# A change to a kernel

A Trainium2 kernel in raw Bass. Each change is traced through the code before it is run; then its result is given, and at the end why.

## The inputs

From the reference program:

~~~python
D_MODEL = 2048
BATCH = 1
SEQ = 256
DEPTH = 1
N_HEADS_ATTN = 8
HEAD_DIM = 128
N_IDX_HEADS = 16
IDX_DIM = 64
TOPK_MAX = 256
Q_BLOCK = 128
N_RET_HEADS = 8
RET_QK_DIM = 128
RET_V_DIM = 256
RET_CHUNK = 128
N_MEM = 256
N_MEM_HEADS = 4
MEM_HEAD_DIM = 256
D_FF = -(-8 * D_MODEL // (3 * 256)) * 256
ROPE_THETA = 10000.0
EPS = 1e-6
N_BRANCHES = 3
A_WIDTH = N_HEADS_ATTN * HEAD_DIM
IDX_Q_WIDTH = N_IDX_HEADS * IDX_DIM
RET_QK_WIDTH = N_RET_HEADS * RET_QK_DIM
RET_V_WIDTH = N_RET_HEADS * RET_V_DIM
MEM_WIDTH = N_MEM_HEADS * MEM_HEAD_DIM
COL_SIZES = (A_WIDTH, A_WIDTH, A_WIDTH, IDX_Q_WIDTH, IDX_DIM, N_IDX_HEADS,
             RET_QK_WIDTH, RET_QK_WIDTH, RET_V_WIDTH, RET_V_WIDTH, MEM_WIDTH, N_BRANCHES * D_MODEL)
COL_SPLITS = tuple(sum(COL_SIZES[:i + 1]) for i in range(len(COL_SIZES) - 1))
IN_COLS = sum(COL_SIZES)
DEPTH_2 = 2
N_A = DEPTH_2 // 2
N_B = DEPTH_2 - N_A
SSM_WIDTH = D_MODEL
SSM_GROUP = 16
SSM_GROUPS = SSM_WIDTH // SSM_GROUP
N_KV = 4
def setup_inputs(seed=0):
    out = dict(first_inputs(seed))
    for name, value in second_inputs(seed + 1).items():
        if name != "x":
            out[name + "_2"] = value
    return out
def setup_inputs(seed=0):
    import zlib
    import numpy as np
    out = dict(_drawn_inputs(seed))
    spreads = {}
    factors = {'g_mem': 6.442,
     'norm_g_2': 8.0,
     'mod_b_2': 8.0,
     'ssm_lam_re_2': 64.0,
     'ssm_lam_im_2': 3.712,
     'ssm_log_step_2': 4.01,
     'ssm_b_re_2': 5.117,
     'ssm_b_im_2': 4.981,
     'ssm_c_re_2': 5.218,
     'ssm_c_im_2': 5.082,
     'ssm_w_glu_2': 3.71,
     'ssm_b_glu_2': 8.0,
     'kv_norm_g_2': 8.0,
     'kv_mod_b_2': 8.0,
     'cmp_pe_2': 8.0,
     'cmp_w1_2': 2.725,
     'cmp_b1_2': 34.723,
     'cmp_b2_2': 64.0,
     'final_norm_g_2': 8.162}
    for name, (base, spread) in spreads.items():
        noise = np.random.default_rng([zlib.crc32(name.encode()), seed]).standard_normal(out[name].shape)
        drawn = base * np.exp(spread * noise) if base else spread * noise
        out[name] = __import__('jax').numpy.asarray(drawn.astype(out[name].dtype))
    for name, factor in factors.items():
        out[name] = (out[name] * factor).astype(out[name].dtype)
    return out
~~~

## The kernel

This version passes the check below. Parts that the changes do not touch are left out, as marked.

~~~python
from contextlib import ExitStack
import concourse.bass as bass
import numpy as np
from concourse import mybir
F32 = mybir.dt.float32
F32R = mybir.dt.float32r
I32 = mybir.dt.int32
ALU = mybir.AluOpType
ACT = mybir.ActivationFunctionType
AX = mybir.AxisListType.X
P = 128
S = 256
D = 2048
TT = S // P
KT = D // P
# ... lines 16 to 29 left out
RING, UNIT = 4, 2048
HALF = UNIT // 2
LEAD = 2
CHUNK = 512
# ... lines 34 to 40 stand in the diff
PHASES = [
    ("mk", 8, 4), ("mv", 8, 4), ("mq", 8, 4), ("ik", 1, 1), ("iq", 8, 4), ("rq", 8, 4), ("rk", 8, 4), ("rv", 16, 8),
    ("aq", 8, 4), ("ak", 8, 4), ("av", 8, 4), ("rg", 16, 8), ("mix", 80, 48), ("wo", 16, 8),
    ("ff0", 2 * FF_PARTS[0], FF_PARTS[0]), ("fo0", FF_PARTS[0], 8), ("ff1", 2 * FF_PARTS[1], FF_PARTS[1]),
# ... lines 45 to 47 left out
def with_mods(units, pieces):
    out, per = [], -(-len(units) // len(pieces))
    for n, piece in enumerate(pieces):
        part, done = units[n * per:(n + 1) * per], 0
        for j, unit in enumerate(part):
            want = min(KT, (j + 1) * KT // (len(part) - 4))
# ... lines 54 to 56 left out
ORDER, B0, NB = [], {}, {}
# ... lines 58 to 74 left out
    B0[_name], NB[_name] = BANKS, _banks
# ... lines 76 to 91 left out
CONSTS_MADE = 6
# ... lines 93 to 113 left out
def spread(phase, tasks=()):
    out, done = [], 0
    units = segment(phase)
    n = sum(x[0] == "unit" for x in units)
    for step in units:
        out += [step]
        if step[0] == "unit":
            want = -(-len(tasks) * (step[2] + 1) // n)
            out += tasks[done:want]
            done = want
            for due in DUE_TURNS:
                due[0] -= 1
            while DUE_TURNS and DUE_TURNS[0][0] == 0:
                out += [DUE_TURNS.pop(0)[1]]
        elif step[2] == KT - 1:
            DUE_TURNS.append([2, ("mod_sum", step[1])])
            DUE_TURNS.append([3, ("mod_turn", step[1])])
    return out
def with_ropes(steps):
    out, due = [], []
    for s in steps:
        out += [s]
        if s[0] == "unit":
            out += due
            due = [("rope", s[1], s[2] // 2)] if s[2] % 2 or s[1] == "ik" else []
    return out + due
def mixer_steps():
    att = heads_in_turn("att", N_ATT)
# ... lines 142 to 150 stand in the diff
    return s + spread("rg", att)
def turned(kind, *js):
    return [("turn_" + kind, j) for j in js]
# ... lines 154 to 158 left out
def nsa_steps():
    s = [("norm", "x3", j) for j in range(KT // 2)] + spread("kvt")
    s += [("cmp_hidden", 0), ("cmp_hidden", 1)]
    s += spread("kvn", [("hn", 0), ("hn", 1), ("cmp_out", 0), ("hn", 2), ("hn", 3), ("cmp_out", 1)])
    s += spread("nq", [("few_cut", "ngate"), ("ngate", 0), ("ngate_back", 0)])
# ... lines 164 to 231 left out
ENDS = {"wo": 1, "fo1": 2, "so": 3, "no": 4}
# ... lines 233 to 243 left out
class Steps:
# ... lines 245 to 249 left out
    def wait(self):
        self.eng.wait_ge(self.sem, self.n if self.i is None else self.i * self.stride + self.n)
# ... lines 252 to 256 left out
def program(nc, A, out, x_kept):
    with ExitStack() as ctx:
# ... lines 259 to 275 left out
        work = sb("work", [P, 7, CHUNK])
# ... lines 277 to 300 left out
        ones = sb("ones", [P, P])
# ... lines 302 to 305 left out
        stat = sb("stat", [P, 64])
# ... lines 307 to 312 left out
        psum = ctx.enter_context(nc.psum_tensor("psum", [P, 8, CHUNK], F32))
# ... lines 314 to 323 left out
        mkT, mv, mqT, o_cT = feats(64, 8), tokens(72, 1024), feats(80, 8), pair(96, 104, 8)
        iqT, score, top = feats(32, 8), tokens(40, S), tokens(42, S)
        rqT, rkT, rv = feats(48, 8), feats(56, 8), tokens(64)
# ... lines 327 to 371 left out
        TMP = (4, 5, 6)
# ... lines 373 to 376 left out
        row, nsa_row = early[:, 0:D], area(80, D)
# ... lines 378 to 387 left out
        def stream_bank(b):
            return psum[:, b % 4, :]
# ... lines 390 to 392 left out
        units_done, first_tile_done = sem("units_done"), sem("first_tile_done")
# ... lines 394 to 396 left out
        evacuated = [sem(f"stream_bank{b}_evacuated") for b in range(4)]
# ... lines 398 to 401 left out
        decay_landed, rows_landed = sem("decay_landed"), sem("rows_landed")
# ... lines 403 to 408 left out
        act_steps, dve_steps, pool_steps = sem("act_steps"), sem("dve_steps"), sem("pool_steps")
# ... lines 410 to 418 left out
        late_landed, y_hi, y_cut, hn_hi, hn_cut = (sem(n) for n in ("late_landed", "y_hi", "y_cut", "hn_hi", "hn_cut"))
        act_hi, act_cut = sem("ffn_hi"), sem("ffn_cut")
        s5_raw_landed, x_again_landed, final_row_landed = sem("s5_raw_landed"), sem("x_again_landed"), sem("final_row_landed")
        consts_made, ff_gate, res_squares = sem("consts_made"), sem("ff_gate"), sem("res_squares")
        few_hi, few_cut = sem("few_hi"), sem("few_cut")
        glu_gate, sel_ready, ssm_gelu = sem("glu_gate"), sem("sel_ready"), sem("ssm_gelu")
        pos_landed, s5_params, mix_part = sem("pos_landed"), sem("s5_params"), sem("mix_part")
# ... lines 426 to 432 left out
        def multiplied(phase, u):
            return units_done, 2 * POS[("unit", phase, u)] + 2
# ... lines 435 to 438 left out
        def emptied(b):
            return evacuated[b % 4], b // 4 + 1
# ... lines 441 to 459 left out
        def _(sp):
# ... lines 461 to 471 left out
            for k in range(2 * TT):
                sp.wait_ge(out_ready, k + 1)
                t, cols = k // 2, slice(k % 2 * (D // 2), (k % 2 + 1) * (D // 2))
# ... lines 475 to 477 left out
        def _(pe):
# ... lines 479 to 503 left out
            def t_unit(phase, u, x, i=None, per=0, uses=0, own_bank=None):
                b, half = (B0[phase] + u // 2, (u % 2) * S) if own_bank is None else (own_bank, 0)
                for h in range(2):
# ... lines 507 to 509 left out
                    for k in range(h * KT // 2, (h + 1) * KT // 2):
# ... lines 511 to 514 left out
                        cols = slice(k * P, (k + 1) * P)
# ... lines 516 to 519 left out
            def n_unit(phase, u, x, kg, groups, b, i=None, per=0, uses=0):
# ... lines 521 to 523 left out
                for h in range(2):
                    slot = cut_half(phase, u, h, i, per)
                    for kk in range(h * KG // 2, (h + 1) * KG // 2):
                        for w in operand[phase](kg * KG + kk) if u == kg and phase in operand else []:
                            pe.wait_ge(*w)
                        cols = slice(kk * CHUNK, (kk + 1) * CHUNK)
# ... lines 530 to 535 left out
            def last_pair(phase, u, x, groups, b):
                for t in range(TT):
                    for n_unit_, kg in ((u, groups - 2), (u + 1, groups - 1)):
                        for h in range(2):
                            slot = cut_half(phase, n_unit_, h)
                            for kk in range(h * KG // 2, (h + 1) * KG // 2):
                                cols = slice(kk * CHUNK, (kk + 1) * CHUNK)
# ... lines 543 to 548 left out
                    if t == 0:
                        mm.then_inc(first_tile_done, 1)
# ... lines 551 to 561 left out
            def mod_sum(piece, n):
                bank = free_side(n)
                pe.wait_ge(cut_done, 2 * POS[("mod", piece, KT - 1)] + 2)
# ... lines 565 to 618 left out
            def side(step):
# ... lines 620 to 646 left out
                elif kind == "idx":
                    h = step[1]
                    if h == 0:
                        pe.wait_ge(roped, ROPE[("rope", "iq", 3)] + 1)
# ... lines 651 to 662 left out
                elif kind == "att_logits":
                    if step[1] == 0:
                        pe.wait_ge(roped, ROPE[("rope", "ak", 3)] + 1)
# ... lines 666 to 711 left out
                elif kind == "ret_scores":
                    h = step[1]
                    bank = free_side(n)
                    if h == 0:
                        pe.wait_ge(roped, ROPE[("rope", "rk", 3)] + 1)
# ... lines 717 to 731 left out
                elif kind in ("turn_y", "turn_mix", "turn_o"):
# ... lines 733 to 737 left out
                    else:
                        for t in range(TT):
                            pe.wait_ge(*emptied(B0["mix"] + 4 * (3 * (j // 2) + 2) + 2 + t))
                    turn_tokens({"turn_y": rv, "turn_mix": mixed, "turn_o": o_tok}[kind], j, n)
                elif kind == "s5_rows":
                    bank = free_side(n)
                    pe.wait_ge(s5_params, 1)
# ... lines 745 to 747 left out
                elif kind == "gate":
# ... lines 749 to 751 left out
                    for c in range(4):
                        mm = pe.matmul(bank[:, c * P:(c + 1) * P], ones[:, :], work[:, TMP[j % 2], c * P:(c + 1) * P],
                                       start=True, stop=True)
                    mm.then_inc(side_done, 1)
# ... lines 756 to 761 stand in the diff
                        g = POS[("unit", "cw", 2 * j + half)]
                        for h in range(2):
                            pe.wait_ge(landed[(2 * g + h) % (2 * RING)], 16 * (g // RING + 1))
# ... lines 765 to 770 left out
                    pe.matmul(bank[:, 0:NKV * N_CMP], b1_rows[0:1, j, :], ones[0:1, 0:NKV * N_CMP], start=False,
# ... lines 772 to 820 left out
            pe.wait_ge(consts_made, CONSTS_MADE)
# ... lines 822 to 851 left out
            def direct_terms(cc):
                bank = free_bank(y_bank(cc - 1))
                pe.wait_ge(ssm_w_ready, cc + 1)
                pe.wait_ge(*emptied(prep_bank(cc)))
# ... lines 856 to 881 left out
            for cc in range(SSM_CHUNKS):
# ... lines 883 to 886 left out
                t_unit("sz", cc, h3T, own_bank=sz_bank(cc))
                if cc + 1 < SSM_CHUNKS:
                    inputs(cc + 1)
# ... lines 890 to 896 stand in the diff
        def _(act):
            did = Steps(act, act_steps)
            for t in range(TT):
# ... lines 900 to 905 stand in the diff
            def squares(tag, src, junk, loaded):
                for t in range(TT):
                    act.wait_ge(loaded[t], 16)
                    if t:
                        act.wait_ge(norm_squares, SQUARES[tag] - 1)
                    act.activation(junk, src[:, t, :], ACT.Square, accum_out=stat[:, 32 + 4 * t:33 + 4 * t]).then_inc(norm_squares, 1)
                for t in range(TT):
                    root(NORMS[tag], t)
            def square_of_sum(tag, t, c, k):
# ... lines 915 to 918 left out
                act.activation(xn[:, 1, D - D // parts:D], xr[:, t, c * D // parts:(c + 1) * D // parts], ACT.Square,
                               accum_out=stat[:, 32 + 4 * t + c:33 + 4 * t + c]).then_inc(norm_squares, 1)
            def squares_of_sum(tag, c):
                for t in range(TT):
                    square_of_sum(tag, t, c, TT * c + t)
# ... lines 924 to 929 stand in the diff
                square_tile(1)
                square_of_sum(tag, 0, 1, 1)
                branch_root(n, 1)
# ... lines 933 to 936 left out
            def local(step):
# ... lines 938 to 940 left out
                elif step[0] == "rms":
                    act.wait_ge(norm_scaled, 4 * TT)
                    squares("x", x_in, tokens(0)[:, 1, :], [x_landed] * TT)
                elif step[0] == "angles":
                    for which in range(2):
# ... lines 946 to 949 left out
                        did.wait()
# ... lines 951 to 953 left out
                elif step[0] == "few_cut":
                    w, m, top_part, _ = few_w[step[1]]
                    if step[1] == "ngate":
                        act.wait_ge(late_landed, 16)
                        act.wait_ge(*multiplied("kvn", 7))
                    else:
                        act.wait_ge(*multiplied("mv", 7))
                    act.activation(r32(top_part[:, 0:KT * m]), w.rearrange("p k n -> p (k n)"), ACT.Copy).then_inc(few_hi, 1)
# ... lines 962 to 970 left out
            def exps(a, src, dst, scale):
                at = 16 + 8 * (a % 2)
                did(act.activation(dst[0], src[0], ACT.Exp, bias=stat[:, at + 2:at + 3], scale=scale,
                                   accum_out=stat[:, at + 4:at + 5]))
                return act.activation(dst[1], src[1], ACT.Exp, bias=stat[:, at + 3:at + 4], scale=scale,
                                      accum_out=stat[:, at + 5:at + 6])
            def copy_bank(phase, b, dst, func=ACT.Copy):
                act.activation(dst, stream_bank(B0[phase] + b), func).then_inc(evacuated[(B0[phase] + b) % 4], 1)
            T_DST = {"mk": mkT, "mq": mqT, "su": uT, "sz": zT[1], "nq": qT}
            N_DST = {"mv": mv, "av": av, "rv": rv}
            def cut(g, i=None, per=0):
                if g >= UNITS or ORDER[g][0] == "mod" or ORDER[g][1] == "cw":
                    return
                for h in range(2):
# ... lines 985 to 989 left out
                    cols = slice(h * HALF, (h + 1) * HALF)
                    act.activation(r32(hi[:, g % RING, cols]), ring[:, g % RING, cols], ACT.Copy).then_inc(hi_made, 1)
            def square(phase, c, t):
                n = (phase == "fo1") * 4 * TT + TT * c + t
                if n:
                    act.wait_ge(res_squares, n)
# ... lines 996 to 1008 stand in the diff
            def unit(phase, u):
                if phase in T_DST and u % 2:
                    act.wait_ge(*multiplied(phase, u))
                    copy_bank(phase, u // 2, both(T_DST[phase], u // 2), ACT.Silu if phase == "sz" else ACT.Copy)
                elif ("rope", phase, u // 2) in ROPE and (u % 2 or phase == "ik"):
                    r = ROPE[("rope", phase, u // 2)]
                    act.wait_ge(*multiplied(phase, u))
                    width = S if phase == "ik" else 2 * S
                    b = B0[phase] + u // 2
                    if r >= 2:
                        act.wait_ge(roped, r - 1)
                    did(act.activation(work[:, TMP[r % 2], 0:width], stream_bank(b)[:, 0:width], ACT.Copy))
                    if r:
                        act.wait_ge(roped, r)
                    half = 32 if phase in ("ik", "iq") else 64
# ... lines 1024 to 1029 left out
                    ins.then_inc(evacuated[b % 4], 1)
                elif phase in N_DST and u % 4 == 3:
                    act.wait_ge(*multiplied(phase, u))
                    c = u // 4
                    for t in range(TT):
                        copy_bank(phase, 2 * c + t, N_DST[phase][:, t, c * CHUNK:(c + 1) * CHUNK])
                elif phase == "rg" and u % 4 == 3:
                    act.wait_ge(*multiplied(phase, u))
                    c = u // 4
                    if c:
                        act.wait_ge(ret_gated, TT * c)
                    for t in range(TT):
                        copy_bank(phase, 2 * c + t, work[:, TMP[t], :], ACT.Silu)
                elif phase == "wo" and u % 4 == 3 and u < 15:
# ... lines 1044 to 1050 stand in the diff
                    act.wait_ge(*multiplied(phase, u))
                    for t in range(TT):
                        act.wait_ge(*emptied(b + t + 2 - 8))
                        act.activation(work[:, (m % 2) * 2 + t, :], stream_bank(b + t),
                                       ACT.Sigmoid).then_inc(evacuated[(b + t) % 4], 1)
                elif phase in ("ff0", "ff1") and u % 2:
                    act.wait_ge(*multiplied(phase, u))
                    act.activation(work[:, u // 2 % 4, 0:S], stream_bank(B0[phase] + u // 2)[:, 0:S],
                                   ACT.Silu).then_inc(ff_gate, 1)
                elif phase == "fo0" and (u + 1) % (FF_PARTS[0] // KG) == 0:
                    act.wait_ge(*multiplied(phase, u))
                    c = u // (FF_PARTS[0] // KG)
                    for t in range(TT):
                        copy_bank(phase, 2 * c + t, y[:, t, c * CHUNK:(c + 1) * CHUNK])
                elif phase == "fo1" and (u + 1) % (FF_PARTS[1] // KG) == 0 and u + 1 < FF_PARTS[1]:
                    c = u // (FF_PARTS[1] // KG)
                    for t in range(TT):
                        act.wait_ge(*emptied(B0[phase] + 2 * c + t))
                        square(phase, c, t)
                elif phase == "glu" and u % 2:
                    act.wait_ge(*multiplied(phase, u))
                    b = u // 2
                    for c in range(2):
                        ins = act.activation(work[:, b % 4, c * S:(c + 1) * S], stream_bank(B0["glu"] + b)[:, c * S:(c + 1) * S],
                                             ACT.Sigmoid, bias=vecs[:, V["b_glu"], 2 * b + c:2 * b + c + 1])
                    ins.then_inc(glu_gate, 1)
                elif phase == "kvt" and u % 2 and u >= 8:
                    act.wait_ge(*multiplied(phase, u))
                    copy_bank(phase, u // 2, both(ksT if u < 12 else kwT, (u // 2) % 2))
                elif phase == "kvn" and u % 4 == 3:
                    act.wait_ge(*multiplied(phase, u))
# ... lines 1082 to 1087 stand in the diff
                    act.wait_ge(*multiplied(phase, u))
                    if c >= 2:
                        act.wait_ge(o_added, O_AFTER[c - 2])
                    for t in range(TT):
                        copy_bank(phase, 2 * c + t, zs[:, c % 2, t, :], ACT.Silu)
            def side(step):
                kind, n = step[0], SIDE[step]
                done = side_read[n % 4]
                if kind == "norm":
# ... lines 1097 to 1110 left out
                elif kind == "idx":
# ... lines 1112 to 1115 left out
                    act.activation(work[:, prob[h % 2], 0:LOW], side_bank(n)[:, 0:LOW], ACT.Relu).then_inc(done, 1)
# ... lines 1117 to 1133 left out
                elif kind == "mod_turn" and step[1] == 2:
                    act.wait_ge(*written(n))
                    act.dma_start(row, A["g_post_ffn"].broadcast_to([P, D])).then_inc(rows_landed, 16)
                elif kind.endswith("_turn") and kind != "mod_turn":
# ... lines 1138 to 1142 left out
                    act.activation(work[:, probT[a % 2], 0:width], side_bank(n)[:, 0:width], ACT.Copy).then_inc(done, 1)
# ... lines 1144 to 1153 left out
                elif kind == "ret_values" and step[1] == N_RET - 1:
                    act.wait_ge(ret_var, 1)
                    act.activation(stat[:, 48:64], stat[:, 48:64], ACT.Sqrt).then_inc(ret_root, 1)
                elif kind == "mod_sum":
                    act.wait_ge(*written(n))
                    act.activation(sums_of(step[1])[:, 0:CHUNK], side_bank(n), ACT.Copy).then_inc(done, 1)
# ... lines 1160 to 1162 left out
                elif kind == "gate":
                    act.wait_ge(*written(n))
                    to = row if step[1] == "s5" else nsa_row
                    act.activation(to[:, step[2] * CHUNK:(step[2] + 1) * CHUNK], side_bank(n), ACT.Copy).then_inc(done, 1)
# ... lines 1167 to 1188 left out
                            local(step)
                    else:
                        side(step)
# ... lines 1192 to 1197 stand in the diff
            act.dma_start(x_in, A["x"].rearrange("(t p) n -> p t n", p=P)).then_inc(x_landed, 16)
            act.dma_start(pos_i, A["positions"].broadcast_to([P, S])).then_inc(pos_landed, 16)
            act.dma_start(s5_raw, A["s5_raw"]).then_inc(s5_raw_landed, 16)
            cut(0)
            steps(MIXER[:KT // 2])
            cut(1)
            steps(MIXER[KT // 2:])
# ... lines 1205 to 1207 left out
            act.dma_start(row, A["g_post_mix"].broadcast_to([P, D])).then_inc(rows_landed, 16)
# ... lines 1209 to 1213 left out
            def load(cc):
                dst = bc_first[cc] if cc < 2 else bc_later[cc % 2]
                for q in range(PAIRS):
                    rows, cols = slice(32 * q, 32 * q + 32), slice(256 * q, 256 * q + 256)
                    act.dma_start(dst[rows, 0:256], A["ssm_bc"][cc, rows, cols]).then_inc(ssm_landed[cc % 2], 16)
                act.dma_start(dst[:, 256:512], A["ssm_bc"][cc, :, SSM_B:SSM_COLS]).then_inc(ssm_landed[cc % 2], 16)
            def prepared(cc):
# ... lines 1221 to 1227 left out
                act.activation(b_turned[cc % 2][:, 1, :], bank[:, 384:512], ACT.Copy,
                               scale=-1.0).then_inc(evacuated[prep_bank(cc) % 4], 2 if last else 1)
            def turns(cc):
# ... lines 1231 to 1233 left out
                did.wait()
                act.activation(whole_t, frac_t, ACT.Identity, bias=round_up[:, 0:1]).then_inc(ssm_turns, 1)
            def tables(cc):
# ... lines 1237 to 1239 left out
                did.wait()
# ... lines 1241 to 1243 left out
            def inputs_turned(cc):
                last = cc == SSM_CHUNKS - 1
                b = su_bank(cc)
                act.wait_ge(*multiplied("su", cc))
                if cc >= 2:
                    act.wait_ge(*emptied(y_bank(cc - 2)))
                act.activation(ssm_u[cc % 2], by_parity(stream_bank(b)[:, 0:S]), ACT.Copy).then_inc(ssm_u_ready, 1)
                act.wait_ge(ssm_u_ready, cc + 1)
                act.nop().then_inc(evacuated[b % 4], 2 if last else 1)
            def gelus(first, end):
                act.wait_ge(*emptied(y_bank(end - 1)))
# ... lines 1255 to 1270 left out
            for cc in range(SSM_CHUNKS):
# ... lines 1272 to 1284 left out
                act.wait_ge(*multiplied("sz", cc))
                act.activation(zT[1][:, cc, :], stream_bank(sz_bank(cc))[:, 0:S],
                               ACT.Silu).then_inc(evacuated[sz_bank(cc) % 4], 2 if cc == SSM_CHUNKS - 1 else 1)
# ... lines 1288 to 1297 left out
            act.dma_start(early[:, 0:LATE], A["late"]).then_inc(late_landed, 16)
# ... lines 1299 to 1302 left out
        def _(dve):
            did = Steps(dve, dve_steps)
            def then(ins):
                did(ins)
                did.wait()
            def rms_scale(tag, t):
# ... lines 1309 to 1312 left out
                dve.tensor_scalar(stat[:, 2 + t:3 + t], stat[:, t:t + 1], 1.0 / D, EPS, ALU.mult, ALU.add).then_inc(norm_mean, 1)
                dve.wait_ge(norm_root, TT * n_norm + t + 1)
                then(dve.reciprocal(stat[:, 4 + t:5 + t], stat[:, 2 + t:3 + t]))
            def rms(tag, src, dst, t):
                rms_scale(tag, t)
                for c in range(D // CHUNK):
                    cols = slice(c * CHUNK, (c + 1) * CHUNK)
                    dve.tensor_scalar(dst[:, t, cols], src[:, t, cols], stat[:, 4 + t:5 + t], None,
                                      ALU.mult).then_inc(norm_scaled, 1)
            def angles():
# ... lines 1323 to 1333 left out
            def s5_states():
# ... lines 1335 to 1387 left out
                did.wait()
                did(dve.tensor_tensor(s5_f[:, 2, :], s5_f_tmp[:, 0, :], s5_f_tmp[:, 1, :], ALU.subtract))
                did(dve.tensor_tensor(s5_f[:, 3, :], s5_f_tmp[:, 2, :], s5_f_tmp[:, 3, :], ALU.add))
                did.wait()
                dve.nop().then_inc(s5_params, 1)
# ... lines 1393 to 1395 left out
            def softmax_tail(a, n, p, masked):
# ... lines 1397 to 1402 left out
                if masked:
                    did(dve.tensor_scalar(rows_of(p, 0), rows_of(p, 0), stat[:, at + 6:at + 7], None, ALU.mult))
                    dve.tensor_scalar(rows_of(p, 1), rows_of(p, 1), stat[:, at + 7:at + 8], None, ALU.mult).then_inc(head_prob, 1)
# ... lines 1406 to 1408 left out
            def gated_tail(a, br, h):
# ... lines 1410 to 1414 left out
                dve.tensor_tensor(to, stat[:, at + 6:at + 8], gates[:, :, br * NQ + h], ALU.mult).then_inc(head_prob, 1)
            def gate_of(a):
                return stat[:, 48 + 2 * (a % 8):50 + 2 * (a % 8)]
            def maximum(a, src, scale):
                at = 16 + 8 * (a % 2)
                if scale == HD ** -0.5:
                    for t in range(TT):
                        did(dve.tensor_reduce(stat[:, at + t:at + t + 1], rows_of(src, t), AX, ALU.max))
                    did.wait()
# ... lines 1424 to 1442 left out
            def rope(step):
# ... lines 1444 to 1451 left out
                dve.wait_ge(*emptied(B0[phase] + b))
                did(dve.tensor_tensor(raw, raw, cos, ALU.mult))
                did(dve.tensor_tensor(swapped, swapped, sin, ALU.mult))
                did.wait()
# ... lines 1456 to 1462 left out
            def local(step):
# ... lines 1464 to 1476 left out
                elif step[0] == "few_cut":
                    w, m, top_part, low_part = few_w[step[1]]
                    dve.wait_ge(few_hi, 1 if step[1] == "idx_w" else 2)
                    dve.tensor_tensor(r32(low_part[:, 0:KT * m]), w.rearrange("p k n -> p (k n)"),
                                      as32(top_part[:, 0:KT * m]), ALU.subtract).then_inc(few_cut, 1)
# ... lines 1482 to 1487 left out
            def side(step):
                kind, n = step[0], SIDE[step]
                done = side_read[n % 4]
                if kind == "norm":
# ... lines 1492 to 1502 left out
                    if shift is not None:
                        did.wait()
# ... lines 1505 to 1538 left out
                elif kind in ("att_logits", "sel_logits", "win_logits"):
# ... lines 1540 to 1545 left out
                    did.wait()
# ... lines 1547 to 1563 left out
                elif kind == "ret_values":
                    h = step[1]
                    dve.wait_ge(*written(n))
                    if h:
                        did.wait()
                    for t in range(TT):
                        did(dve.bn_stats(bn[:, t, :], side_bank(n)[:, t * RETV:(t + 1) * RETV]))
                    did.wait()
# ... lines 1572 to 1574 left out
                    dve.tensor_copy(rv[:, :, h * RETV:(h + 1) * RETV], flat2(side_bank(n))).then_inc(done, 1)
                    if h == N_RET - 1:
                        dve.wait_ge(*read(n))
                        did.wait()
                        dve.tensor_scalar(stat[:, 48:64], ret_stat[:, :, 1], EPS, None, ALU.add).then_inc(ret_var, 1)
# ... lines 1580 to 1587 left out
                        did.wait()
# ... lines 1589 to 1635 left out
                elif kind in ("cmp_values", "sel_values", "win_values"):
# ... lines 1637 to 1647 left out
                    if br == 0:
                        t = step[2]
                        head = gates[:, t, HPG * g:HPG * (g + 1)].unsqueeze(2).broadcast_to([P, HPG, P])
                        part = work[:, TMP[1], :]
# ... lines 1652 to 1654 left out
                        dve.tensor_tensor(o_tok[:, t, g * CHUNK:(g + 1) * CHUNK], part, zs[:, c % 2, t, :],
                                          ALU.mult).then_inc(o_added, 1)
                    else:
                        h = step[1]
                        part = work[:, TMP[1], 0:2 * P].rearrange("p (t d) -> p t d", t=TT)
# ... lines 1660 to 1663 left out
                        dve.wait_ge(*read(n))
                        then(dve.tensor_tensor(part, part, zs[:, c % 2, :, at:at + P], ALU.mult))
                        dve.tensor_tensor(o, o, part, ALU.add).then_inc(o_added, 1)
# ... lines 1667 to 1672 stand in the diff
                        pe_ = cmp_pe[:, j, half * CMP_STRIDE:(half + 1) * CMP_STRIDE]
                        ins = dve.tensor_tensor(
                            cin[:, j, half, g0:g0 + 2, :].rearrange("p g (n r) -> p (g n) r", r=CMP_STRIDE),
                            stream_bank(b).rearrange("p (m r) -> p m r", r=CMP_STRIDE),
                            pe_.unsqueeze(1).broadcast_to([P, 2 * S // CMP_STRIDE, CMP_STRIDE]), ALU.add)
                    ins.then_inc(evacuated[b % 4], 1)
                elif phase == "rg" and u % 4 == 3:
                    c = u // 4
                    for t in range(TT):
                        dve.wait_ge(*emptied(B0[phase] + 2 * c + t))
                        yc = rv[:, t, c * CHUNK:(c + 1) * CHUNK]
                        dve.tensor_tensor(yc, yc, work[:, TMP[t], :], ALU.mult).then_inc(ret_gated, 1)
                elif phase == "fo1" and (u + 1) % (FF_PARTS[1] // KG) == 0 and u + 1 < FF_PARTS[1]:
                    dve.wait_ge(*multiplied(phase, u))
# ... lines 1687 to 1691 left out
                elif phase == "mix" and u % MIX_HALF + 1 in MIX_ENDS:
# ... lines 1693 to 1695 left out
                    dve.wait_ge(*multiplied(phase, u))
                    for t in range(TT):
                        dst = mixed[:, t, c * CHUNK:(c + 1) * CHUNK]
                        gate = work[:, (m % 2) * 2 + t, :]
                        dve.wait_ge(*emptied(b - 2 + t))
                        if br == 0:
                            dve.tensor_tensor(dst, stream_bank(b + t), gate, ALU.mult).then_inc(evacuated[(b + t) % 4], 1)
                        else:
                            dve.tensor_tensor(gate, stream_bank(b + t), gate, ALU.mult).then_inc(mix_part, 1)
                            dve.wait_ge(mix_part, c * 4 + (br - 1) * 2 + t + 1)
                            dve.wait_ge(*emptied(b - 4 + t))
                            dve.tensor_tensor(dst, dst, gate, ALU.add).then_inc(evacuated[(b + t) % 4], 1)
                elif phase in ("ff0", "ff1") and u % 2:
                    k = u // 2
                    b, tile = B0[phase] + k, k + (phase == "ff1") * FF_PARTS[0]
                    top_part, low_part = (x[:, k, :] for x in actT)
                    whole = work[:, k % 4, S:2 * S]
                    dve.wait_ge(ff_gate, tile + 1)
                    dve.tensor_tensor(whole, stream_bank(b)[:, S:2 * S], work[:, k % 4, 0:S],
                                      ALU.mult).then_inc(evacuated[b % 4], 1)
                    dve.wait_ge(*emptied(b))
                    dve.tensor_scalar(r32(top_part), whole, 1.0, None, ALU.mult).then_inc(act_hi, 1)
# ... lines 1718 to 1723 stand in the diff
                    b = u // 2
                    sig = work[:, b % 4, :]
                    top_part, whole = both(zT[0], b), both(zT[1], b)
# ... lines 1727 to 1730 left out
                    dve.tensor_tensor(r32(whole), whole, as32(top_part), ALU.subtract).then_inc(evacuated[(B0["glu"] + b) % 4], 1)
# ... lines 1732 to 1734 left out
            def cut(g, i=None, per=0, per_hi=0, halves_=(0, 1)):
                if g >= UNITS:
                    return
                if ORDER[g][1] == "cw":
                    dve.wait_ge(cut_done, 2 * g)
                    dve.nop().then_inc(cut_done, 2)
                    return
                for h in halves_:
                    cols = slice(h * HALF, (h + 1) * HALF)
                    slot = ring[:, g % RING, cols]
                    if ORDER[g][0] == "unit":
                        value = 2 * HI[g] - 1 + h
                        dve.wait_ge(hi_made, value if i is None else i * (2 * per_hi) + value)
                        dve.tensor_tensor(r32(slot), slot, as32(hi[:, g % RING, cols]), ALU.subtract).then_inc(cut_done, 1)
# ... lines 1749 to 1767 left out
            def steps(todo):
                for step in todo:
# ... lines 1770 to 1774 left out
                        if step[0] != "mod":
                            local(step)
                    else:
                        side(step)
            def times_gain(n, c, t):
# ... lines 1780 to 1797 stand in the diff
                    dve.wait_ge(x_again_landed, 16)
                for c in range(2):
                    cols = slice(c * (D // 2), (c + 1) * (D // 2))
                    dve.scalar_tensor_tensor(out=xr[:, t, cols], in0=y[:, t, cols], scalar=stat[:, 42 + t:43 + t],
                                             in1=xr[:, t, cols], op0=ALU.mult, op1=ALU.add).then_inc(res_added, 1)
            def add_gated(phase, c, t):
                tag = "s5" if phase == "so" else "nsa"
                gate = row if phase == "so" else nsa_row
# ... lines 1806 to 1810 left out
                dve.wait_ge(*((first_tile_done, ENDS[phase]) if (c, t) == (3, 0) else multiplied(phase, 4 * c + 3)))
                b = B0[phase] + 2 * c + t
                cols = slice(c * CHUNK, (c + 1) * CHUNK)
# ... lines 1814 to 1817 left out
                dve.tensor_tensor(part, stream_bank(b), gate[:, cols], ALU.mult).then_inc(evacuated[b % 4], 1)
                dve.wait_ge(*emptied(b))
                dve.tensor_tensor(x, x, part, ALU.add).then_inc(res_added, 1)
                if phase == "no":
                    dve.wait_ge(final_row_landed, 16)
                    dve.wait_ge(res_added, added + 1)
                    did(dve.tensor_tensor(y_out[:, t, cols], x, final_row[:, cols], ALU.mult))
            dve.wait_ge(consts_landed, 32)
            dve.wait_ge(consts_made, CONSTS_MADE)
            for t in range(TT):
                dve.wait_ge(mem_landed[t], 16)
            for t in range(TT):
                rms("mem", mem_in, mem_in, t)
            dve.wait_ge(act_ready, 1)
            cut(0)
            steps(MIXER[:KT // 2])
            cut(1)
# ... lines 1835 to 1840 stand in the diff
            steps(BEFORE_FFN)
            for part in FFN:
                steps(part)
            def modulation(row_, gain, scale, n):
# ... lines 1845 to 1848 left out
            for t in range(TT):
                dve.wait_ge(*((first_tile_done, ENDS["fo1"]) if t == 0 else multiplied("fo1", FF_PARTS[1] - 1)))
                both_parts(3, t)
                add_branch(1, t)
            for t in range(TT):
                rms("x2", xr, xn, t)
# ... lines 1855 to 1908 left out
            for cc in range(SSM_CHUNKS):
# ... lines 1910 to 1921 left out
                did.wait()
# ... lines 1923 to 1926 left out
                did.wait()
# ... lines 1928 to 1930 left out
            skip(SSM_CHUNKS - 1).then_inc(evacuated[y_bank(SSM_CHUNKS - 1) % 4], 1)
            for q in range(4):
                dve.wait_ge(y_hi, q + 1)
                dve.tensor_tensor(r32(yT[1][:, 4 * q:4 * q + 4, :]), uT[:, 4 * q:4 * q + 4, :], as32(yT[0][:, 4 * q:4 * q + 4, :]),
                                  ALU.subtract).then_inc(y_cut, 1)
            steps(S5_GLU + S5_OUT)
# ... lines 1937 to 1943 stand in the diff
                add_gated("no", 3, t)
                rms_scale("out", t)
                for half in range(2):
                    z = y_out[:, t, half * (D // 2):(half + 1) * (D // 2)]
                    dve.tensor_scalar(z, z, stat[:, 4 + t:5 + t], None, ALU.mult).then_inc(out_ready, 1)
        @block.gpsimd
        def _(pool):
            did = Steps(pool, pool_steps)
            pool.memset(ones[:, :], 1.0).then_inc(consts_made, 1)
            pool.memset(half_pi[:, :], float(np.pi / 2)).then_inc(consts_made, 1)
            pool.memset(round_up[:, :], ROUND).then_inc(consts_made, 1)
            pool.memset(minus_half_pi[:, :], -float(np.pi / 2)).then_inc(consts_made, 1)
            pool.memset(ikT, 0.0).then_inc(consts_made, 1)
            did(pool.memset(turn_sign, 1.0))
            did.wait()
            for which, start, end in ((0, 0, 64), (1, 0, 32), (1, 64, 96)):
                did(pool.memset(turn_sign[start:end, which:which + 1], -1.0))
                did.wait()
            pool.nop().then_inc(consts_made, 1)
            pool.wait_ge(s5_params, 1)
            pool.wait_ge(res_added, RES_ADDED["x2"])
            did(pool.memset(block_mask, 0.0))
            did.wait()
            for q in range(PAIRS):
                did(pool.memset(block_mask[32 * q:32 * q + 32, 32 * q:32 * q + 32], 1.0))
                did.wait()
            def turned(cc):
                pool.wait_ge(*emptied(prep_bank(cc)))
# ... lines 1972 to 1976 left out
                did.wait()
# ... lines 1978 to 1982 left out
            for cc in range(SSM_CHUNKS):
# ... lines 1984 to 1990 left out
                did.wait()
# ... lines 1992 to 2007 left out
def kernel(**inputs):
# ... lines 2009 to 2013 left out
    cols, at = {}, 0
    for name, n in (("aq", 1024), ("ak", 1024), ("av", 1024), ("iq", 1024), ("ik", 64), ("iw", 16), ("rq", 1024),
                    ("rk", 1024), ("rv", 2048), ("rg", 2048), ("mq", 1024), ("ga", D), ("gb", D), ("gc", D)):
        cols[name] = w[:, at:at + n]
# ... lines 2018 to 2022 left out
    mix = [n_units(cols["ga"]).reshape(4, 4, P, UNIT), n_units(x["w_branch_a"][0]).reshape(4, 2, P, UNIT),
# ... lines 2024 to 2089 left out
    for part, name in enumerate(("ssm_b_re_2", "ssm_b_im_2")):
# ... lines 2091 to 2095 left out
    for part, name in enumerate(("ssm_c_re_2", "ssm_c_im_2")):
# ... lines 2097 to 2114 left out
~~~

## The check

Each version is built for the chip and then run in the instruction-level simulator with its race detector on. The run must end, and the outputs must be finite and agree with the reference within bounds. A version can fail by a data race, a semaphore race, a deadlock, NaN or inf, wrong values, a read of memory that it has not written, or a refusal by the build. The simulator fills memory that was never written with NaN and refuses most reads of bytes that still belong to an earlier tile.

## Change 1, to the kernel above

~~~diff
--- before.py
+++ after.py
@@ -34,7 +34,7 @@
 KG = 4
 FF_PARTS = (24, FF_T - 24)
 PIECES = ["s5_scale", "s5_shift", "s5_gate", "kv_shift", "kv_scale", "nsa_shift", "nsa_scale", "nsa_gate"]
-MOD_RUNS = [(("mv", "mq", "ik", "iq", "rq", "rk", "rv", "aq", "ak"), (0, 1)), (("mix",), (3, 4)), (("ff0",), (5, 6)), (("ff1",), (2,)),
+MOD_RUNS = [(("mq", "ik", "iq", "rq", "rk", "rv", "aq", "ak"), (0, 1)), (("mix",), (3, 4)), (("ff0",), (5, 6)), (("ff1",), (2,)),
             (("kvn", "nq"), (7,))]
 SUMS_BEFORE = {1: 0, 4: 3, 6: 5, 2: 6}
 MIX_PIECE, MIX_HALF = 3, 40
@@ -142,9 +142,11 @@
     ret = [x for h in range(N_RET + 1) for x in [("ret_scores", h)] * (h < N_RET) + [("ret_values", h - 1)] * (h > 0)]
     idx = [("idx_w", 0), ("idx_w_back", 0)] + [("idx", h) for h in range(N_IDX)]
     topk = [("topk", t, r) for t in range(TT) for r in range(TOPK // 16)] + [("topk_end",)]
-    s = [("norm", "mem", j) for j in range(KT // 2)] + [("rms", "x")]
-    s += spread("mk", [("norm", "x", j) for j in range(KT // 2)] + [("angles",)])
-    s += spread("mv", [("s5_params", part) for part in range(5)]) + spread("mq")
+    s = [("norm", "mem", j) for j in range(KT // 2)] + spread("mk", [("rms", "x"), ("angles",)])
+    x_norm = [("norm", "x", j) for j in range(KT // 2)]
+    params = [("s5_params", part) for part in range(5)]
+    s += spread("mv", x_norm[:2] + params[:1] + x_norm[2:4] + params[1:2] + x_norm[4:6] + params[2:3] + x_norm[6:] + params[3:])
+    s += spread("mq")
     s += with_ropes(spread("ik") + spread("iq", heads_in_turn("mem", N_MEM) + [("few_cut", "idx_w")]))
     s += with_ropes(spread("rq", idx[:9])) + with_ropes(spread("rk", idx[9:])) + spread("rv", topk)
     s += with_ropes(spread("aq", ret[:6])) + with_ropes(spread("ak", ret[6:12])) + spread("av", ret[12:] + [("s5_params", 5), ("s5_rows",)])
@@ -756,6 +758,7 @@
                 elif kind == "cmp_hidden":
                     j = step[1]
                     bank = free_side(n)
+                    pe.wait_ge(late_landed, 16)
                     for b in range(2):
                         pe.wait_ge(*emptied(B0["kvt"] + 2 * j + b))
                     for half in range(2):
@@ -890,7 +893,6 @@
                     direct_terms(cc + 1)
                 outputs(cc)
             steps(S5_GLU + S5_OUT)
-            pe.wait_ge(late_landed, 16)
             steps(NSA)
             steps(NSA_OUT)
         @block.scalar
@@ -900,6 +902,9 @@
                 act.dma_start(mem_in[:, t, :], A["mem"][t * P:(t + 1) * P, :]).then_inc(mem_landed[t], 16)
             act.dma_start(cst[:, :], A["cst"]).then_inc(consts_landed, 16)
             act.dma_start(early[:, 0:512], A["early"]).then_inc(consts_landed, 16)
+            def load_root_table():
+                did(act.activation(stat[:, 44:45], ones[:, 0:1], ACT.Sqrt))
+                did.wait()
             def root(n_norm, t):
                 act.wait_ge(norm_mean, TT * n_norm + t + 1)
                 act.activation(stat[:, 2 + t:3 + t], stat[:, 2 + t:3 + t], ACT.Sqrt).then_inc(norm_root, 1)
@@ -924,6 +929,7 @@
                     if c == NORM_PARTS[tag] - 1:
                         root(NORMS[tag], t)
             def branch_and_sum(n, tag, square_tile):
+                load_root_table()
                 square_tile(0)
                 branch_root(n, 0)
                 square_of_sum(tag, 0, 0, 0)
@@ -996,13 +1002,15 @@
                 at = 32 + 4 * t + c
                 act.activation(work[:, TMP[0], :], y[:, t, c * CHUNK:(c + 1) * CHUNK], ACT.Square,
                                accum_out=stat[:, at:at + 1]).then_inc(res_squares, 1)
-            def copied_square(c, t):
-                copy_bank("wo", 2 * c + t, y[:, t, c * CHUNK:(c + 1) * CHUNK])
-                act.wait_ge(*emptied(B0["wo"] + 2 * c + t))
-                square("wo", c, t)
+            def wo_square(c, t):
+                b = B0["wo"] + 2 * c + t
+                if c or t:
+                    act.wait_ge(res_squares, TT * c + t)
+                act.activation(work[:, TMP[0], :], stream_bank(b), ACT.Square,
+                               accum_out=stat[:, 32 + 4 * t + c:33 + 4 * t + c]).then_inc(res_squares, 1)
             def last_of_wo(t):
                 act.wait_ge(*((first_tile_done, ENDS["wo"]) if t == 0 else multiplied("wo", 15)))
-                copied_square(3, t)
+                wo_square(3, t)
             def last_of_fo1(t):
                 act.wait_ge(*emptied(B0["fo1"] + 6 + t))
                 square("fo1", 3, t)
@@ -1044,7 +1052,7 @@
                     c = u // 4
                     act.wait_ge(*multiplied(phase, u))
                     for t in range(TT):
-                        copied_square(c, t)
+                        wo_square(c, t)
                 elif phase == "mix" and u % MIX_HALF + 1 in MIX_GATES:
                     m = 6 * (u // MIX_HALF) + MIX_GATES.index(u % MIX_HALF + 1)
                     b = B0["mix"] + 4 * m
@@ -1082,6 +1090,8 @@
                     for t in range(TT):
                         copy_bank(phase, u // 4 * 2 + t, (vs if u < 4 else vw)[:, t, :])
                 elif phase in ("so", "no") and u and (u % 4 == 0 or u == 15):
+                    if u == 15:
+                        load_root_table()
                     squares_of_sum("x3" if phase == "so" else "out", (u - 1) // 4)
                 elif phase == "nz" and u % 4 == 3:
                     c = u // 4
@@ -1192,6 +1202,8 @@
             def branch_root(n, t):
                 act.wait_ge(res_mean, TT * n + t + 1)
                 act.activation(stat[:, 40 + t:41 + t], stat[:, 40 + t:41 + t], ACT.Sqrt).then_inc(res_root, 1)
+            act.wait_ge(consts_made, CONSTS_MADE)
+            load_root_table()
             squares("mem", mem_in, tokens(0)[:, 0, :], mem_landed)
             act.wait_ge(consts_landed, 32)
             act.activation(c_act[:, :], vecs[:, V["c"], :], ACT.Silu).then_inc(act_ready, 1)
@@ -1667,6 +1679,7 @@
             def unit(phase, u):
                 if phase == "kvt" and u % 2 and u < 8:
                     j, b = u // 4, B0["kvt"] + u // 2
+                    dve.wait_ge(late_landed, 16)
                     dve.wait_ge(*multiplied(phase, u))
                     g0 = 2 * (u // 2 % 2)
                     for half in range(2):
@@ -1718,6 +1731,7 @@
                     dve.wait_ge(act_hi, tile + 1)
                     dve.tensor_tensor(r32(low_part), whole, as32(top_part), ALU.subtract).then_inc(act_cut, 1)
                 elif phase == "wo" and u % 4 == 3 and u < 15:
+                    dve.wait_ge(*multiplied(phase, u))
                     for t in range(TT):
                         times_gain(0, u // 4, t)
                 elif phase == "glu" and u % 2:
@@ -1780,18 +1794,24 @@
                 cols = slice(c * CHUNK, (c + 1) * CHUNK)
                 dve.wait_ge(rows_landed, 16 * (n + 1))
                 dve.wait_ge(res_squares, TT * (4 * n + c) + t + 1)
-                did(dve.tensor_tensor(y[:, t, cols], y[:, t, cols], row[:, cols], ALU.mult))
+                if n == 0:
+                    b = B0["wo"] + 2 * c + t
+                    dve.tensor_tensor(y[:, t, cols], stream_bank(b), row[:, cols], ALU.mult).then_inc(evacuated[b % 4], 1)
+                else:
+                    did(dve.tensor_tensor(y[:, t, cols], y[:, t, cols], row[:, cols], ALU.mult))
             def both_parts(c, t):
                 b = B0["fo1"] + 2 * c + t
                 yc = y[:, t, c * CHUNK:(c + 1) * CHUNK]
                 dve.wait_ge(*emptied(B0["fo0"] + 2 * c + t))
                 dve.tensor_tensor(yc, stream_bank(b), yc, ALU.add).then_inc(evacuated[b % 4], 1)
             def add_branch(n, t):
-                times_gain(n, 3, t)
-                did.wait()
+                dve.wait_ge(res_squares, TT * (4 * n + 3) + t + 1)
                 then(dve.tensor_reduce(stat[:, 40 + t:41 + t], stat[:, 32 + 4 * t:36 + 4 * t], AX, ALU.add))
                 dve.tensor_scalar(stat[:, 40 + t:41 + t], stat[:, 40 + t:41 + t], 1.0 / D, EPS, ALU.mult,
                                   ALU.add).then_inc(res_mean, 1)
+                times_gain(n, 3, t)
+                if n == 0:
+                    dve.wait_ge(*emptied(B0["wo"] + 6 + t))
                 dve.wait_ge(res_root, TT * n + t + 1)
                 then(dve.reciprocal(stat[:, 42 + t:43 + t], stat[:, 40 + t:41 + t]))
                 if n == 0:
@@ -1835,6 +1855,7 @@
             steps(MIXER[KT // 2:])
             steps(MIX + OUT)
             for t in range(TT):
+                dve.wait_ge(*((first_tile_done, ENDS["wo"]) if t == 0 else multiplied("wo", 15)))
                 add_branch(0, t)
             for t in range(TT):
                 rms("x1", xr, xn, t)
@@ -1937,7 +1958,6 @@
             for t in range(TT):
                 add_gated("so", 3, t)
                 rms("x3", xr, xn, t)
-            dve.wait_ge(late_landed, 16)
             steps(NSA)
             steps(NSA_OUT)
             for t in range(TT):
~~~

### Trace

1. Hunks in order.
- `MOD_RUNS`: "mv" leaves the first run (pieces 0 and 1).
- `mixer_steps`: `("rms","x")` and `("angles",)` become mk tasks. The eight x norms and `s5_params` 0-4 become mv tasks.
- PE `cmp_hidden`: gains a `late_landed` wait; PE loses the one before `steps(NSA)`.
- ACT: `load_root_table` writes `stat[:, 44:45]` from `ones`; called at start, in `branch_and_sum`, and at u 15 of so/no.
- ACT: `copied_square` becomes `wo_square`, squaring straight from PSUM; `y` is no longer copied by ACT.
- DVE kvt: gains a `late_landed` wait; DVE loses the one before `steps(NSA)`.
- DVE wo: waits on `multiplied`. `times_gain` for n = 0 reads the bank and increments `evacuated`. `add_branch` reduces first, then applies the gain. A wait precedes `add_branch(0, t)`.

2. Mod counts. The run has mq 8 + ik 1 + iq 8 + rq 8 + rk 8 + rv 16 + aq 8 + ak 8 = 65 units. `per` is 33, so the parts are 33 and 32. `want` divides by 29 and 28: all 16 mods are out at j = 28 of 33 and j = 27 of 32, leaving four units. The turns come due two and three units later, so both pieces turn inside their run. The sum buffers are not printed; the tables come from the same list for every engine.

3. Schedule. mk has 8 units and 2 tasks: `want` is 1 for u = 0..3 and 2 from u = 4, so rms follows unit 0 and angles unit 4. mv has 13 tasks: `want` is 2, 4, 5, 7, 9, 10, 12, 13. Order is norm 0, 1, params 0, norm 2, 3, params 1, norm 4, 5, params 2, norm 6, 7, params 3, 4. Every name appears once. `MIXER[:KT // 2]` is still the eight mem norms, so `cut(1)` keeps its place.

4. Can rms x stall inside mk? ACT waits `norm_scaled, 4 * TT` = 8. DVE gives 2 x 4 = 8 in `rms("mem", ...)` before any step, so it cannot. The junk `tokens(0)[:, 1, :]` was already written between the mem norms and mk in the passing schedule, with memory features still to be read by mk and mv; overlap there would already have spoiled them.

5. Do late x norms collide with mv? At u = 3 ACT writes `mv`, `tokens(72, 1024)`, while x norms are unfinished. The places of `x_in`, the x features and the s5 scratch are left out. The x features had already to coexist with live memory features during mk. For mq, unit 0 follows norm 7 on PE, and its operand waits go through `operand[phase]`, whose table is left out. No printed line shows an overlap or a missing wait.

6. `load_root_table` at the start: ACT reads `ones` after `act.wait_ge(consts_made, CONSTS_MADE)`. Pool makes six increments (five memsets, then the nop) before its `s5_params` wait, so no cycle arises. The value 1.0 is written, and sqrt of it is finite. Printed columns of `stat` stop at 43 on one side and start again at 48 on the other. `did.wait()` orders each rewrite of column 44 on ACT.

7. wo bank lifecycle, c = 0, t = 0. ACT waits `multiplied("wo", 3)`, squares bank B0, and raises `res_squares` to 1. DVE waits `TT * (4 * n + c) + t + 1` = 1, then multiplies the same bank into `y` and increments `evacuated[b % 4]`. Is this a two-engine PSUM collision? The `res_squares` wait separates the reads. At c = 1, t = 1 the count is 4 on both sides; at c = 3, t = 1 it is 8. Junk `work[:, TMP[0], :]` is guarded by `act.wait_ge(res_squares, TT * c + t)` except on the first trip. That trip follows `multiplied("wo", 3)`, whose PE work consumed the mixed result, well after the rg gate.

8. Does PE overwrite a bank ACT still reads? PE's refill goes by `evacuated`, now raised by DVE after ACT's increment was seen, so the chain covers both readers. One increment per bank remains: ACT's copy used to give it, DVE's multiply does now. `emptied(b)` thresholds stay right. The operands are one PSUM and one SBUF tensor, legal for the Vector engine.

9. Could the move of evacuation to DVE deadlock? c = 2 units refill banks 0 and 1, emptied by DVE at step u = 3, which needs ACT's square at u = 3 and `rows_landed` 16. c = 3 needs banks 2 and 3, emptied at u = 7. `act.dma_start(row, A["g_post_mix"]...)` stands after the MIXER steps; whether `steps(MIX + OUT)` follows it is left out, though its position among the setup lines reads as before. Nothing printed makes a cycle.

10. `add_branch(0, 0)`: DVE waits `first_tile_done`, then `res_squares` 7. It reduces four squares and sends `res_mean`. `times_gain(0, 3, 0)` follows, then the wait on `emptied(B0["wo"] + 6)`. Is `y` for c = 0..2 complete, since those multiplies no longer count in `did`? The Trainium skill calls VectorE's queue strict FIFO but says it does not make a same-engine read-after-write safe without a semaphore. Here the wait is on the completion of a later DVE instruction, and `then(dve.reciprocal(...))` waits on another. Under the strict FIFO those completions stand behind the earlier multiplies; `softmax_tail` publishes two writes through one increment on the second the same way. Bank 2 + t also shares bank 6 + t's semaphore.

11. n = 1: `times_gain(1, 3, t)` uses `did`. The `then(reciprocal)` that follows waits for the whole `did` count, multiply included, before `scalar_tensor_tensor` reads `y`. Removing the early `did.wait()` loses nothing for the reduce: it reads only ACT's squares, covered by `res_squares` 15 and 16. `square("fo1", ...)` reads `y` before that increment, so the in-place multiply is ordered.

12. Does the ACT side of `branch_and_sum` cycle with DVE? Square tile 0 gives 7, DVE gives `res_mean`, ACT roots it, DVE adds into `xr`, ACT squares the first half, then tile 1 gives 8. DVE's tile 1 waits only for that 8. `square_of_sum` rewrites `stat[:, 32]` after `branch_root`, hence after the reduce.

13. `late_landed`. Printed DVE reads of `cmp_pe` follow the new wait in kvt, u = 1 to 7. PE reads `b1_rows` after its new wait in `cmp_hidden`; `cmp_out` and `ngate` come later on PE. ACT's `few_cut` keeps its own wait. The DMA overwriting `early` is issued by ACT at an unchanged place. The x3 norms that now precede the wait show no printed use of `early`.

14. Forecast. The riskiest new access is the pair of reads of each wo bank, closed by `dve.wait_ge(res_squares, TT * (4 * n + c) + t + 1)` and the DVE increment of `evacuated`. The remaining doubt lies in unseen buffer places for x, the s5 scratch and mq's operand waits. The printed lines show no fault, so a pass is expected.

Verdict before the run: it passes the check (chance of passing: 75 in 100).

### Result

The version passed the check. It also gave the right result on a Trainium2 chip.

## Why change 1 passed

A near version failed with a data race:

~~~text
PsumBankConflict: PSUM bank conflict (core 0): DVE READ(psum) and the earlier Activation READ(psum) both use PSUM bank 1, partitions 0-31, and nothing orders them: the earlier instruction is Activation instruction #661 and engine DVE is only synchronized with Activation instructions through #660.
Prior Instruction I-23358 : ACT Activation wait:S[units_done]>=506 out=[dt.float32@work_set+2048:[[3584, 128], [1, 512]], dt.float32@stat_set+32:[[64, 128], [1, 1]]] in=[dt.float32@psum_set+512:[[4096, 128], [1, 512]], 0, 1, 0] func=ActivationFunctionType.Square  update:S[res_squares]++1
[cut]
~~~

From that version to this one:

~~~diff
--- before.py
+++ after.py
@@ -1793,15 +1793,11 @@
             def times_gain(n, c, t):
                 cols = slice(c * CHUNK, (c + 1) * CHUNK)
-                squared = res_squares, TT * (4 * n + c) + t + 1
                 dve.wait_ge(rows_landed, 16 * (n + 1))
+                dve.wait_ge(res_squares, TT * (4 * n + c) + t + 1)
                 if n == 0:
                     b = B0["wo"] + 2 * c + t
-                    did(dve.tensor_tensor(y[:, t, cols], stream_bank(b), row[:, cols], ALU.mult))
-                    did.wait()
-                    dve.wait_ge(*squared)
-                    dve.nop().then_inc(evacuated[b % 4], 1)
-                    return
-                dve.wait_ge(*squared)
-                did(dve.tensor_tensor(y[:, t, cols], y[:, t, cols], row[:, cols], ALU.mult))
+                    dve.tensor_tensor(y[:, t, cols], stream_bank(b), row[:, cols], ALU.mult).then_inc(evacuated[b % 4], 1)
+                else:
+                    did(dve.tensor_tensor(y[:, t, cols], y[:, t, cols], row[:, cols], ALU.mult))
             def both_parts(c, t):
                 b = B0["fo1"] + 2 * c + t
@@ -1810,9 +1806,11 @@
                 dve.tensor_tensor(yc, stream_bank(b), yc, ALU.add).then_inc(evacuated[b % 4], 1)
             def add_branch(n, t):
-                times_gain(n, 3, t)
-                did.wait()
+                dve.wait_ge(res_squares, TT * (4 * n + 3) + t + 1)
                 then(dve.tensor_reduce(stat[:, 40 + t:41 + t], stat[:, 32 + 4 * t:36 + 4 * t], AX, ALU.add))
                 dve.tensor_scalar(stat[:, 40 + t:41 + t], stat[:, 40 + t:41 + t], 1.0 / D, EPS, ALU.mult,
                                   ALU.add).then_inc(res_mean, 1)
+                times_gain(n, 3, t)
+                if n == 0:
+                    dve.wait_ge(*emptied(B0["wo"] + 6 + t))
                 dve.wait_ge(res_root, TT * n + t + 1)
                 then(dve.reciprocal(stat[:, 42 + t:43 + t], stat[:, 40 + t:41 + t]))
~~~

The easiest place to break is the new double read of each wo bank. ACT squares `stream_bank(b)` straight from PSUM, and DVE multiplies the same bank by `row`. The Trainium skill's PSUM page states that two engines on one bank and quadrant at once collide, reads against reads included, so the two reads need an order.

`times_gain` gives it: `dve.wait_ge(res_squares, TT * (4 * n + c) + t + 1)` stands before `dve.tensor_tensor(y[:, t, cols], stream_bank(b), row[:, cols], ALU.mult)`. For c = 0, t = 0 the value is 1, which only the first `wo_square` raises.

The near version issued that multiply first and placed `dve.wait_ge(*squared)` after it, ahead of the nop that raised `evacuated`. PE's refill was still held back, but DVE's read was not. The message fits this: Activation #661 is a Square into `stat_set+32` (column 32, so c = 0, t = 0) from `psum_set+512`, bank 1, with DVE synchronized only through #660. The wait on `multiplied` orders DVE after PE, not after ACT.

In this version the multiply itself raises `evacuated`, after `res_squares` was seen, so PE's refill follows both readers.

The trace in hindsight. Step 7 decided it: it ran the waits as 1, 4 and 8 and named the `res_squares` wait as what separates the two reads, the very order the near version lacked. Step 8 then closed PE's refill. No step's conclusion proved false. Two wordings are loose: step 1 says that `("angles",)` and `s5_params` 0-4 "become" mk and mv tasks, which they already were, and step 12's "waits only for that 8" leaves out tile 1's printed waits on `multiplied("wo", 15)`, `emptied` and `res_root`, none of which closes a cycle. Recounted: 65 units in parts of 33 and 32, mv targets 2 to 13, `res_squares` 7 and 8, then 15 and 16.

Steps 5 and 9 rested on left-out lines (buffer places, `operand`, the order around the `row` DMA), and step 7's first-trip junk remark on an unquoted chain. The pass settles those doubts for this check, and the chip run gave the right result.

To carry over. When a change lets two engines read one PSUM bank and quadrant directly instead of through an SBUF copy, check that the second engine is ordered after the first reader, as by a wait on its semaphore, before its own read, not merely before the bank is released.
